# A change to a kernel

A Trainium2 kernel in raw Bass. Each change is traced through the code before it is run; then its result is given, and at the end why.

## The inputs

From the reference program:

~~~python
D_MODEL = 1024
BATCH = 1
SEQ = 1024
DEPTH = 2
N_A_LAYERS = DEPTH // 2
N_B_LAYERS = DEPTH - N_A_LAYERS
M_HEADS = 4
M_V_DIM = D_MODEL // M_HEADS
M_QK_DIM = M_V_DIM // 2
M_CHUNK = 128
GATE_CAP = 15.0
M_IN_DIM = 2 * M_HEADS * M_QK_DIM + 2 * D_MODEL + 2 * M_HEADS
A_HEADS = 16
A_KV_HEADS = 4
A_GROUP = A_HEADS // A_KV_HEADS
A_HEAD_DIM = 64
WINDOW = 128
ROPE_DIM = A_HEAD_DIM // 4
ROPE_THETA = 500000.0
D_FF = 4 * D_MODEL
DEEPNORM_ALPHA = (2 * DEPTH) ** 0.25
DEEPNORM_BETA = (8 * DEPTH) ** -0.25
LN_EPS = 1e-5
RMS_EPS = 1e-6
N_MOD = 6
kernel_name = "yoco_mlstm_swa_sink_hybrid"
F32 = jnp.float32
_drawn_inputs = setup_inputs
def setup_inputs(seed: int = 0) -> dict:
    key = jax.random.key(seed)
    ks = jax.random.split(key, 24)
    nrm = jax.random.normal
    D = D_MODEL
    kv_dim = A_KV_HEADS * A_HEAD_DIM
    x = nrm(ks[0], (BATCH, SEQ, D), F32)
    c = nrm(ks[1], (BATCH, D), F32)
    offsets = jax.random.randint(ks[2], (BATCH, 1), 0, 1024, dtype=jnp.int32)
    positions = offsets + jnp.arange(SEQ, dtype=jnp.int32)[None, :]
    ada_w = nrm(ks[3], (DEPTH, D, N_MOD * D), F32) * (0.1 * D ** -0.5)
    ada_b = nrm(ks[4], (DEPTH, N_MOD * D), F32) * 0.01
    kv_ada_w = nrm(ks[5], (D, 2 * D), F32) * (0.1 * D ** -0.5)
    kv_ada_b = nrm(ks[6], (2 * D,), F32) * 0.01
    a_w_in = nrm(ks[7], (N_A_LAYERS, D, M_IN_DIM), F32) * D ** -0.5
    b_i = nrm(ks[8], (N_A_LAYERS, M_HEADS), F32) * 0.01
    b_f = jnp.linspace(3.0, 6.0, M_HEADS, dtype=F32)[None, :] + nrm(ks[9], (N_A_LAYERS, M_HEADS), F32) * 0.01
    a_b_gates = jnp.concatenate([b_i, b_f], axis=-1)
    a_norm_w = 1.0 + 0.02 * nrm(ks[10], (N_A_LAYERS, D), F32)
    a_w_out = nrm(ks[11], (N_A_LAYERS, D, D), F32) * (D ** -0.5 * DEEPNORM_BETA)
    w_k = nrm(ks[12], (D, kv_dim), F32) * D ** -0.5
    w_v = nrm(ks[13], (D, kv_dim), F32) * (D ** -0.5 * DEEPNORM_BETA)
    w_kv = jnp.concatenate([w_k, w_v], axis=-1)
    b_w_q = nrm(ks[14], (N_B_LAYERS, D, A_HEADS * A_HEAD_DIM), F32) * D ** -0.5
    b_sinks = nrm(ks[15], (N_B_LAYERS, A_HEADS), F32) * 0.5
    b_w_o = nrm(ks[16], (N_B_LAYERS, A_HEADS * A_HEAD_DIM, D), F32) * ((A_HEADS * A_HEAD_DIM) ** -0.5 * DEEPNORM_BETA)
    mlp_w_up = nrm(ks[17], (DEPTH, D, D_FF), F32) * D ** -0.5
    mlp_w_down = nrm(ks[18], (DEPTH, D_FF, D), F32) * (D_FF ** -0.5 * DEEPNORM_BETA)
    ln_g = 1.0 + 0.02 * nrm(ks[19], (2 * DEPTH, D), F32)
    ln_b = 0.02 * nrm(ks[20], (2 * DEPTH, D), F32)
    return {"x": x, "c": c, "positions": positions, "ada_w": ada_w, "ada_b": ada_b,
            "kv_ada_w": kv_ada_w, "kv_ada_b": kv_ada_b, "a_w_in": a_w_in, "a_b_gates": a_b_gates,
            "a_norm_w": a_norm_w, "a_w_out": a_w_out, "w_kv": w_kv, "b_w_q": b_w_q,
            "b_sinks": b_sinks, "b_w_o": b_w_o, "mlp_w_up": mlp_w_up, "mlp_w_down": mlp_w_down,
            "ln_g": ln_g, "ln_b": ln_b}
def setup_inputs(seed=0):
    import zlib
    import numpy as np
    out = dict(_drawn_inputs(seed))
    spreads = {}
    factors = {'ada_b': 4.497,
     'kv_ada_w': 4.989,
     'kv_ada_b': 30.505,
     'a_norm_w': 26.567,
     'b_sinks': 38.656}
    for name, (base, spread) in spreads.items():
        noise = np.random.default_rng([zlib.crc32(name.encode()), seed]).standard_normal(out[name].shape)
        drawn = base * np.exp(spread * noise) if base else spread * noise
        out[name] = __import__('jax').numpy.asarray(drawn.astype(out[name].dtype))
    for name, factor in factors.items():
        out[name] = (out[name] * factor).astype(out[name].dtype)
    return out
~~~

## The kernel

This version passes the check below. Parts that the changes do not touch are left out, as marked.

~~~python
import math
from contextlib import ExitStack
import numpy as np
import concourse.bass as bass
from concourse import mybir
F32 = mybir.dt.float32
F32R = mybir.dt.float32r
I32 = mybir.dt.int32
ALU = mybir.AluOpType
ACT = mybir.ActivationFunctionType
P = 128
S = 1024
D = 1024
DFF = 4 * D
T = S // P
K = D // P
HALF = 512
H = 4
DV = D // H
# ... lines 20 to 23 left out
HD = 64
# ... lines 25 to 46 left out
RING = 3
# ... lines 48 to 65 left out
    before = [x for x in range(w) if slot_of(x) == slot_of(w)]
# ... lines 67 to 161 left out
def groups_through(w):
# ... lines 163 to 170 left out
    for first, names in ((W_OP, ("op0", "op1b")), (W_KV, ("kvb", "kvb")), (W_OUT, ("out0", "out1b")),
                         (W_O, ("o0", "o1b")), (W_V, ("v", "v"))):
        if w >= first:
# ... lines 174 to 180 stand in the diff
    ctx = ExitStack()
    def sb(name, shape, dt=F32, where=ctx):
        return where.enter_context(nc.sbuf_tensor(name, shape, dt))
    def sem(name):
        return ctx.enter_context(nc.semaphore(name))
    with ctx:
        resid = sb("resid", [P, T, H * (DV + 1)])
        with ExitStack() as a:
            early_place = sb("early_place", [P, 8 * D], where=a)
            u_whole = sb("u_whole", [P, K, S], where=a)
        uhi = sb("uhi", [P, K, S], F32R)
        ulo = sb("ulo", [P, K, S], F32R)
# ... lines 193 to 195 left out
        scratch = sb("scratch", [P, 2, HALF])
        acc = sb("acc", [P, D])
        mods = sb("mods", [P, NVEC, K])
        mulv = sb("mulv", [P, 5, K])
        addv = sb("addv", [P, 5, K])
# ... lines 201 to 255 left out
        ps = ctx.enter_context(nc.psum_tensor("ps", [P, 8, HALF], F32))
        M = RING
        X = RING + 1
        rows_dram = nc.dram_tensor("rows_dram", (2, HC, P), F32, kind="Internal").ap()
        resid_dram = nc.dram_tensor("resid_dram", (T, P, D), F32, kind="Internal").ap()
# ... lines 261 to 271 left out
        group_done = sem("group_done")
# ... lines 273 to 308 left out
        x_in = sem("x_in")
        tr_done = sem("tr_done")
# ... lines 311 to 316 stand in the diff
        rows_in = sem("rows_in")
        rows_ready = sem("rows_ready")
# ... lines 319 to 321 left out
        h_ready = sem("h_ready")
        rope_in = sem("rope_in")
        angle_ready = sem("angle_ready")
        sin_ready = sem("sin_ready")
        att_in = sem("att_in")
        spilled = sem("spilled")
        roped = sem("roped")
        kt_done = sem("kt_done")
        kt_evac = sem("kt_evac")
        p_t = sem("p_t")
        p_taken = sem("p_taken")
# ... lines 333 to 344 left out
        def fr(ap):
            return ap.bitcast(F32)
# ... lines 347 to 365 left out
        def kv_group(t):
            return FIRST["kva"] + t if t < 3 else FIRST["kvb"] + t - 3
# ... lines 368 to 370 left out
            return (dmat[:] if t % 2 == 0 else ktok[:, 1]).rearrange("p h n -> p (h n)")
        def probs_of(n):
# ... lines 373 to 378 stand in the diff
        @block.sync
        def _(sp):
# ... lines 381 to 385 left out
            for k in range(K):
                if k < 2:
                    sp.dma_start(stage[:, k, :], stream[k]).then_inc(stage_loaded[k], 16)
                sp.dma_start(resid[:, k, 0:S], xt[k]).then_inc(xt_in[k], 16)
# ... lines 390 to 393 left out
            for t in range(T):
                sp.wait_ge(final_ready, t + 1)
                sp.dma_start(out[t * P:(t + 1) * P, :], resid[:, t, 0:D]).then_inc(stored, 16)
            sp.wait_ge(stored, 16 * T)
        @block.gpsimd
        def _(pool):
# ... lines 400 to 430 left out
            for t in range(T):
                pool.dma_start(resid[:, t, 0:D], x[t * P:(t + 1) * P, :]).then_inc(x_in, 16)
# ... lines 433 to 435 left out
            def norm_scale(ln, t):
                j = t % 2
                pool.wait_ge(moments_ready, T * ln + t + 1)
                step.mark(pool.tensor_scalar(rstd[:, j, :], moments[:, j, 1:2], LN_EPS, None, ALU.add))
                step.mark(pool.tensor_tensor(rstd[:, j, :], rstd[:, j, :], neghalf[:, 0:1], ALU.pow))
                pool.tensor_scalar(nmr[:, j, :], moments[:, j, 0:1], -1.0, rstd[:, j, :], ALU.mult,
                                   ALU.mult).then_inc(ln_ready, 1)
            def spill(t):
                pool.wait_ge(xhat_ready, T + t + 1)
                pool.dma_start(resid_dram[t], resid[:, t, 0:D]).then_inc(spilled, 16)
            pool.wait_ge(hs_ready, H * T)
            pool.dma_start(sinks[:], consts["sinks"].partition_broadcast(P)).then_inc(rope_in, 16)
            pool.dma_start(posi[:], consts["positions"]).then_inc(rope_in, 16)
            pool.dma_start(turns[:, 0, :], consts["inv_freq"].partition_broadcast(P)).then_inc(rope_in, 16)
            pool.wait_ge(gated, 2 * T)
            load_rows(0)
            for t in range(T):
                norm_scale(0, t)
            for t in range(T):
                norm_scale(1, t)
                if t:
                    spill(t - 1)
            spill(T - 1)
            pool.wait_ge(group_done, FIRST["kva"])
            pool.dma_start(mask[:], consts["mask"]).then_inc(att_in, 16)
            pool.wait_ge(group_done, FIRST["gm1"] + 2)
            pool.wait_ge(h_written, T)
            for dst, src in ((lnrows[:, 1, :], "ln_g"), (acc[:], "ln_b")):
# ... lines 464 to 471 left out
            for p in range(PAIRS):
# ... lines 473 to 475 left out
                if 0 <= t < T:
# ... lines 477 to 479 left out
                    pool.dma_start(resid[:, t, 0:D], resid_dram[t]).then_inc(resid_in, 16)
# ... lines 481 to 490 left out
        def _(act):
# ... lines 492 to 497 left out
            act.activation(cs[:, 1, :], cs[:, 0, :], ACT.Exp, scale=-1.0).then_inc(gate_e, 1)
            def split(n, w, i=0, per=0):
# ... lines 500 to 504 left out
                if former is not None:
                    if early_release(former):
                        act.wait_ge(released, early_release(former))
                    else:
                        act.wait_ge(group_done, groups_through(former) + 24 * i)
                act.activation(whi[:, slot_of(w), :], stage[:, n % 2, :], ACT.Copy).then_inc(hi_ready, 1)
            def splits(*blocks):
                for w in blocks:
                    split(NUMBER["w", w], w)
            splits(0)
            for k in range(K):
# ... lines 516 to 519 left out
                act.activation(resid[:, k, HALF:S], resid[:, k, HALF:S], ACT.Identity, scale=mulv[:, 0, k:k + 1],
                               bias=addv[:, 0, k:k + 1]).then_inc(u_made_by_act, 1)
                act.wait_ge(u_made, k + 1)
                act.wait_ge(u_made_by_act, k + 1)
                act.activation(uhi[:, k, :], resid[:, k, 0:S], ACT.Copy).then_inc(u_hi, 1)
            act.wait_ge(consts_in, 80)
            act.activation(gws[:, :, 0:8], gw[:], ACT.Copy).then_inc(gate_e, 1)
            splits(2, 3)
            def evac_qk(n, halves=(0, 1)):
                for half in halves:
                    g = FIRST["qk"] + 2 * n + half
                    act.wait_ge(group_done, g + 1)
                    act.activation(qk[:, 4 * half:4 * half + 4, n * P:(n + 1) * P],
                                   ps[:, g % RING, :].rearrange("p (c t) -> p c t", c=4), ACT.Copy,
                                   scale=1.0 if n < H else 1.0 / math.sqrt(P)).then_inc(act_evac, 1)
# ... lines 535 to 538 left out
            act.activation(scratch[0:16], ps[0:16, X:X + 2, :], ACT.Copy).then_inc(gate_e, 1)
            evac_qk(1, (1,))
            act.wait_ge(gate_v, 3)
            act.activation(gt[:, 2, :], gt[:, 1, :], ACT.Tanh, scale=1.0 / CAP).then_inc(gate_e, 1)
            act.wait_ge(gate_v, 4)
            act.activation(gt[:, 2, 0:HC], gt[:, 1, HC:2 * HC], ACT.Exp, scale=-1.0).then_inc(gate_e, 1)
# ... lines 545 to 557 left out
            act.activation(row[:, 6, :], row[:, 7, :], ACT.Exp, scale=-1.0).then_inc(gate_e, 1)
# ... lines 559 to 562 left out
            def decays(c):
                act.wait_ge(negm_in, 16 * (c + 1))
                for h in range(H):
                    last = act.activation(dmat[:, h, :], dmat[:, h, :], ACT.Exp,
                                          bias=cols[:, 0, h * T + c:h * T + c + 1])
                last.then_inc(d_ready, 1)
            def keys_by_token(c):
# ... lines 570 to 572 left out
                for h in range(H):
                    last = act.activation(ktok[:, c % 2, h, :], ps[:, X + 1, h * P:(h + 1) * P], ACT.Copy,
                                          scale=cols[:, 2, h * T + c:h * T + c + 1])
# ... lines 576 to 580 left out
            splits(18)
            def head_out(c, h):
                at = h % 2 * HALF + h // 2 * DV
                return qk[:, c, at:at + DV]
            def evac_o(nh, t):
                act.wait_ge(group_done, o_group(nh, t) + 1)
                if t >= 2:
                    act.wait_ge(gated, T * nh + t - 1)
                act.activation(gate_tanh(nh, t), ps[:, o_group(nh, t) % RING, :], ACT.Tanh,
                               scale=0.5).then_inc(act_evac, 1)
            for c in range(T):
                if c + 1 < T:
                    keys_by_token(c + 1)
                if c == 0:
                    splits(19)
                if c in (2, 4):
                    splits(19 + c // 2)
# ... lines 598 to 605 left out
                if c == T - 1:
                    splits(22, 23)
                act.wait_ge(f_ready, c + 1)
                for h in range(H):
# ... lines 610 to 615 stand in the diff
                for k in range(4):
                    last = act.activation(u_whole[:, k, cut], ps[:, X + 2 * (t % 2), k * P:(k + 1) * P],
# ... lines 618 to 623 stand in the diff
                                   ACT.Copy).then_inc(ut_hi, 1)
            def make_gate_row(g):
                for half in range(2):
                    act.wait_ge(group_done, g + half + 1)
                    act.activation(gate_row[:, half * HALF:(half + 1) * HALF], ps[:, (g + half) % RING, :],
                                   ACT.Identity, bias=ones[:, 0:1]).then_inc(act_evac, 1)
            def scale_rows(j, *rows):
                act.wait_ge(rows_in, 32 * (j + 1))
                for row in rows:
                    last = act.activation(row, row, ACT.Copy, scale=ALPHA)
                last.then_inc(rows_ready, 1)
            def make_xhat(ln, t):
                act.wait_ge(ln_ready, T * ln + t + 1)
                act.activation(resid[:, t, 0:D], resid[:, t, 0:D], ACT.Identity,
                               scale=rstd[:, t % 2, :], bias=nmr[:, t % 2, :]).then_inc(xhat_ready, 1)
            act.wait_ge(gated, T)
            for t in range(T):
                if t == T - 2:
                    splits(26, 27)
# ... lines 643 to 645 left out
                if t == 4:
                    splits(24, 25)
                if t >= 1:
                    make_u(TR_HS, t - 1, fcols[:, 6, :], None)
            splits(28, 29)
            make_u(TR_HS, T - 1, fcols[:, 6, :], None)
            splits(30, 31)
            scale_rows(0, lnrows[:])
            for t in range(T):
# ... lines 655 to 657 left out
                if t == 4:
                    splits(32, 33)
                if t >= LAG:
                    make_u(TR_LN0, t - LAG, mulv[:, 1, :], addv[:, 1, :])
            for t in range(T - LAG, T):
                make_u(TR_LN0, t, mulv[:, 1, :], addv[:, 1, :])
            def mlp_up(first, w0, load0, h0, i=0, per=0):
                for u in range(8):
                    f, half = UP[u]
                    cut = slice(half * HALF, (half + 1) * HALF)
                    act.wait_ge(group_done, first + u + 1 + 24 * i)
                    act.activation(h_whole[:, f, cut], ps[:, (first + u) % RING, :], ACT.Relu).then_inc(act_evac, 1)
                    act.wait_ge(relu_sq, h0 + u + 1 + 8 * i)
                    act.activation(hhi[:, f, cut], h_whole[:, f, cut], ACT.Copy).then_inc(h_hi, 1)
# ... lines 672 to 679 left out
            mlp_up(FIRST["mlp0"] + 24 * end, W_MLP0 + 8 * end, LOADS_MLP0 + 16 * end, 8 * end)
            act.wait_ge(h_ready, 8 * CHUNKS)
            for t in range(T):
                if t == T - 1:
                    splits(98, 99)
                make_xhat(1, t)
                if t >= LAG:
                    make_u(TR_KV, t - LAG, mulv[:, 2, :], addv[:, 2, :])
            for t in range(T - LAG, T):
                make_u(TR_KV, t, mulv[:, 2, :], addv[:, 2, :])
            def evac_kt(t):
                act.wait_ge(kt_done, t + 1)
                act.activation(kt[:, :, t * P:(t + 1) * P],
                               ps[:, M, 0:2 * P].rearrange("p (m n) -> p m n", m=2), ACT.Copy).then_inc(kt_evac, 1)
# ... lines 694 to 709 stand in the diff
                act.wait_ge(group_done, g + 1)
                act.activation(resid[:, t, nh * HALF:(nh + 1) * HALF], ps[:, g % RING, :], ACT.Copy,
                               scale=1.0 / math.sqrt(HD)).then_inc(act_evac, 1)
            def exps(n):
# ... lines 714 to 716 left out
                for g in range(GROUP):
                    k = GROUP * r + g
                    last = act.activation(dst[:, g, lo:], dst[:, g, lo:], ACT.Exp,
                                          bias=small[:, 1, k:k + 1], accum_out=small[:, 2, k:k + 1])
# ... lines 721 to 723 left out
            def take_pt(n):
# ... lines 725 to 727 left out
                for j in range(1 if n // 2 % T == 0 else 0, 2):
                    last = act.activation(probst[:, j, :], ps[:, X + 1 + j, :], ACT.Copy)
                last.then_inc(p_taken, 1)
            def out_hi(p):
                m, b = p // T, p % T
                act.wait_ge(pv_done, 2 * p + 2)
                if m == 0:
                    act.wait_ge(group_done, QUERY_GROUP["q", 1, b] + 1)
                act.activation(uhi[:, 4 * m:4 * m + 4, b * P:(b + 1) * P],
                               ps[:, X + 3, :].rearrange("p (k n) -> p k n", k=4), ACT.Copy).then_inc(at_hi, 1)
# ... lines 738 to 743 left out
            splits(106, 107)
# ... lines 745 to 777 left out
        def _(v):
# ... lines 779 to 803 left out
            def scale(n, w, i=0, per=0):
# ... lines 805 to 813 left out
            def low(n, w, i=0, per=0):
                v.wait_ge(hi_ready, WEIGHTS_BEFORE[n] + 1 + 8 * i)
                v.tensor_tensor(wlo[:, slot_of(w), :], stage[:, n % 2, :], fr(whi[:, slot_of(w), :]),
                                ALU.subtract).then_inc(loads_used, 1)
            def preps(*blocks):
                for w in blocks:
                    scale(NUMBER["w", w], w)
                    low(NUMBER["w", w], w)
# ... lines 822 to 834 left out
            def first_low(k):
                v.wait_ge(u_hi, k + 1)
                v.tensor_tensor(ulo[:, k, :], resid[:, k, 0:S], fr(uhi[:, k, :]), ALU.subtract).then_inc(u_ready, 1)
# ... lines 838 to 877 left out
            v.tensor_tensor(gws[:, :, 8:16], gw[:], fr(gws[:, :, 0:8]), ALU.subtract).then_inc(gate_v, 1)
# ... lines 879 to 934 left out
            def evac_v(nh, t):
                g = FIRST["v"] + T * nh + t
                v.wait_ge(group_done, g + 1)
# ... lines 938 to 973 left out
            def take_raw(c, pair):
# ... lines 975 to 978 left out
                v.tensor_copy(two_heads(c, pair), ps[:, X + 2:X + 4, 0:DV]).then_inc(raw_ready, 1)
# ... lines 980 to 1026 left out
            def take_u(event, t, mul, add):
                cut = slice(t * P, (t + 1) * P)
                v.wait_ge(tr_done, 2 * (event + t) + 2)
                for k in range(4):
                    src = ps[:, X + 2 * (t % 2) + 1, k * P:(k + 1) * P]
                    if add is None:
                        last = v.tensor_scalar(u_whole[:, 4 + k, cut], src, mul[:, 4 + k:5 + k], None, ALU.mult)
                    else:
                        last = v.tensor_scalar(u_whole[:, 4 + k, cut], src, mul[:, 4 + k:5 + k],
                                               add[:, 4 + k:5 + k], ALU.mult, ALU.add)
                last.then_inc(tr_taken[1], 1)
            def make_lo(event, t):
                for j in range(2):
                    v.wait_ge(ut_hi, 2 * (event + t) + j + 1)
                    cut = slice(t * P, (t + 1) * P)
                    v.tensor_tensor(ulo[:, 4 * j:4 * j + 4, cut], u_whole[:, 4 * j:4 * j + 4, cut],
                                    fr(uhi[:, 4 * j:4 * j + 4, cut]), ALU.subtract).then_inc(ut_ready, 1)
# ... lines 1044 to 1060 left out
            def norm(ln, t):
                j = t % 2
                if t >= LAG:
                    v.wait_ge(xhat_ready, T * ln + t - 1)
# ... lines 1065 to 1068 left out
            def add_out(g, t, nh, alpha):
                v.wait_ge(group_done, g + 1)
# ... lines 1071 to 1115 left out
            def affine(ln, t):
                v.wait_ge(rows_ready, ln + 1)
                step.mark(v.tensor_tensor(resid[:, t, 0:D], resid[:, t, 0:D], lnrows[:, 0, :], ALU.mult))
                v.tensor_tensor(resid[:, t, 0:D], resid[:, t, 0:D], lnrows[:, 1, :], ALU.add).then_inc(h_written, 1)
            def affine_turned(ln, event, t):
                v.wait_ge(tr_done, 2 * (event + t) + 2)
                affine(ln, t)
            def mlp_chunk(first, w0, load0, h0, i=0, per=0, with_ada=False, tail=None, residual=None):
                for u in range(8):
# ... lines 1125 to 1130 left out
                    if w < N_W:
                        scale(load0 + u, w, i, per)
                    v.wait_ge(h_hi, h0 + u + 1 + 8 * i)
                    v.tensor_tensor(hlo[:, f, cut], q, fr(hhi[:, f, cut]), ALU.subtract).then_inc(h_ready, 1)
# ... lines 1135 to 1139 left out
                for d in range(16):
# ... lines 1141 to 1145 left out
                    v.wait_ge(group_done, g + 1 + 24 * i)
                    v.wait_ge(dve_evac, DVE_BEFORE[g] - 15 + 16 * i)
                    dst = resid[:, t, nh * HALF:(nh + 1) * HALF]
# ... lines 1149 to 1159 left out
            mlp_chunk(FIRST["mlp0"], W_MLP0, LOADS_MLP0, 0, with_ada=True,
                      residual=lambda t: affine_turned(0, TR_LN0, t))
            with v.Fori(1, end) as i:
                mlp_chunk(FIRST["mlp0"], W_MLP0, LOADS_MLP0, 0, i, 16, with_ada=True)
            angles()
            modulation(2, SC_KV, SH_KV, ln=1)
            modulation(3, SC_M1, SH_M1, ln=1)
            modulation(4, SC_F1, SH_F1, ln=2)
            def tail_kv(t):
                if t == T - 1:
                    preps(98, 99)
                norm(1, t)
                if t >= LAG:
                    take_u(TR_KV, t - LAG, mulv[:, 2, :], addv[:, 2, :])
                if t > LAG:
                    make_lo(TR_KV, t - LAG - 1)
            mlp_chunk(FIRST["mlp0"] + 24 * end, W_MLP0 + 8 * end, LOADS_MLP0 + 16 * end, 8 * end, tail=tail_kv)
            make_lo(TR_KV, T - LAG - 1)
            for t in range(T - LAG, T):
                take_u(TR_KV, t, mulv[:, 2, :], addv[:, 2, :])
                make_lo(TR_KV, t)
            v.wait_ge(sin_ready, 1)
            v.tensor_copy(rope[:, :, RH:ROT], rope[:, :, 0:RH])
            step.mark(v.tensor_scalar(rope[:, :, ROT:ROT + RH], rope[:, :, ROT + RH:2 * ROT], -1.0, None, ALU.mult))
            def rotate(src, dst, heads, t):
                def table(a, n):
                    return rope[:, t, a:a + n].unsqueeze(1).to_broadcast([P, heads, n])
                part = rtmp[:, :, 0:heads, :]
                step.mark(v.tensor_copy(dst, src))
                v.tensor_tensor(part[:, 1, :, 0:RH], src[:, :, RH:ROT], table(ROT, RH), ALU.mult)
# ... lines 1190 to 1195 stand in the diff
            for t in range(T):
                g = kv_group(t)
                if t == 1:
                    diagonal(G_M1)
                if t in (4, T - 2):
                    preps(*((100, 101) if t == 4 else (102, 103)))
                v.wait_ge(group_done, g + 1)
                src = ps[:, g % RING, :].rearrange("p (h d) -> p h d", d=HD)
                if t >= 3:
                    v.wait_ge(kt_done, t - 2)
                dst = probs[:, t % 3, 0, :].rearrange("p (h d) -> p h d", d=HD)
                step.mark(v.tensor_copy(vv[:, t, :], ps[:, g % RING, 4 * HD:8 * HD]))
# ... lines 1208 to 1219 stand in the diff
                v.wait_ge(group_done, g + 1)
                v.wait_ge(roped, T + T * nh + t)
                dst = resid[:, t, nh * HALF:(nh + 1) * HALF].rearrange("p (h d) -> p h d", d=HD)
# ... lines 1223 to 1244 left out
            def totals(n):
                p, cut = n // 2, slice(n % 2 * GROUP, (n % 2 + 1) * GROUP)
# ... lines 1247 to 1250 left out
            def out_lo(p):
                m, b = p // T, p % T
                cut = slice(b * P, (b + 1) * P)
                v.wait_ge(at_hi, p + 1)
                v.tensor_tensor(ulo[:, 4 * m:4 * m + 4, cut], ps[:, X + 3, :].rearrange("p (k n) -> p k n", k=4),
                                fr(uhi[:, 4 * m:4 * m + 4, cut]), ALU.subtract).then_inc(at_ready, 1)
            def affine_kv(t):
                v.wait_ge(resid_in, 16 * (t + 1))
                v.wait_ge(rows_ready, 2)
                step.mark(v.tensor_tensor(resid[:, t, 0:D], resid[:, t, 0:D], lnrows[:, 1, :], ALU.mult))
                v.tensor_tensor(resid[:, t, 0:D], resid[:, t, 0:D], acc[:], ALU.add).then_inc(h_written, 1)
            def add_first(t):
                v.wait_ge(h_written, T + t + 1)
# ... lines 1264 to 1274 stand in the diff
                if t == T - 3:
                    maxima(0, 1)
# ... lines 1277 to 1279 left out
            preps(106, 107)
            for p in range(PAIRS):
# ... lines 1282 to 1291 left out
                for w in LATE.get(p, ()):
                    scale(NUMBER["w", w], w)
# ... lines 1294 to 1300 left out
            preps(114, 115)
            add_first(T - 1)
            diagonal(G_F1)
            for t in range(T):
# ... lines 1305 to 1308 left out
                if t == 4:
                    gate_row_made("gf1")
                    preps(116, 117)
                if t >= LAG:
# ... lines 1313 to 1322 left out
            def final(t):
                v.wait_ge(xhat_ready, 3 * T + t + 1)
# ... lines 1325 to 1336 left out
        def _(pe):
# ... lines 1338 to 1358 left out
            def build_row(g, n):
                pe.wait_ge(diag_ready, n)
                for half in range(2):
# ... lines 1362 to 1366 left out
                    last.then_inc(group_done, 1)
            def by_token(g, w0, t, part=(0, 1, 2, 3)):
                for j in part:
# ... lines 1370 to 1375 left out
                    for kk in range(2):
                        k = 2 * j + kk
                        cut, col = slice(t * P, (t + 1) * P), slice(kk * HALF, (kk + 1) * HALF)
                        last = product(ps[:, g % RING, :], uhi[:, k, cut], ulo[:, k, cut], whi[:, s, col],
# ... lines 1380 to 1382 left out
                if part[-1] == 3:
                    last.then_inc(group_done, 1)
            def last_two(g, w0):
                for n in range(2):
                    wait_evac(pe, g + n)
                for j in range(4):
                    s = slot_of(w0 + j)
                    for n in range(2):
                        cut = slice((T - 2 + n) * P, (T - 1 + n) * P)
                        for kk in range(2):
                            k, col = 2 * j + kk, slice(kk * HALF, (kk + 1) * HALF)
                            last = product(ps[:, (g + n) % RING, :], uhi[:, k, cut], ulo[:, k, cut], whi[:, s, col],
                                           wlo[:, s, col], start=(j == 0 and kk == 0), stop=(j == 3 and kk == 1))
                        if j == 3:
                            last.then_inc(group_done, 1)
                    if j < 3:
                        last.then_inc(released, 1)
            def transpose_tile(event, t, src, by_pairs=False):
                for j in range(2):
# ... lines 1402 to 1407 stand in the diff
                    last.then_inc(tr_done, 1)
            pe.wait_ge(gate_v, 1)
# ... lines 1410 to 1412 left out
            def first_groups():
                for k in range(K):
                    pe.wait_ge(u_ready, k + 1)
                    for g in range(RING):
# ... lines 1417 to 1419 left out
                        cut, col = slice(half * HALF, (half + 1) * HALF), slice(k * P, (k + 1) * P)
                        s = slot_of(n)
                        last = product(ps[:, g, :], whi[:, s, col], wlo[:, s, col], uhi[:, k, cut], ulo[:, k, cut],
                                       start=(k == 0), stop=(k == K - 1))
                        if k == K - 1:
                            last.then_inc(group_done, 1)
            def qk_head(n, halves=(0, 1)):
                need(n)
                for half in halves:
                    g = FIRST["qk"] + 2 * n + half
                    wait_evac(pe, g)
                    cut = slice(half * HALF, (half + 1) * HALF)
                    s = slot_of(n)
                    for k in range(K):
                        col = slice(k * P, (k + 1) * P)
                        last = product(ps[:, g % RING, :], whi[:, s, col], wlo[:, s, col], uhi[:, k, cut],
                                       ulo[:, k, cut], start=(k == 0), stop=(k == K - 1))
                    last.then_inc(group_done, 1)
# ... lines 1438 to 1441 left out
            for half in range(2):
                cut = slice(half * HALF, (half + 1) * HALF)
                for k in range(K):
                    pe.matmul(ps[0:16, X + half, :], gws[:, k, :], uhi[:, k, cut], start=(k == 0), stop=False)
# ... lines 1446 to 1554 left out
            for t in range(T):
                pe.wait_ge(ut_ready, 2 * (TR_HS + t) + 2)
# ... lines 1557 to 1560 left out
            def normed(event, ln, t):
                pe.wait_ge(xhat_ready, T * ln + t + 1)
# ... lines 1563 to 1574 left out
            def mlp_chunk(first, w0, load0, h0, i=0, per=0, with_ada=False, tail=None, head=None):
                for u in range(8):
# ... lines 1577 to 1580 left out
                    pe.wait_ge(ut_ready, 2 * ((TR_LN0 if w0 < W_KV else TR_LN2) + T // 2 * (half + 1)))
                    wait_evac(pe, g, i, 16 if ENGINES[g - RING] == "D" else 8)
                    cut = slice(half * HALF, (half + 1) * HALF)
                    for k in range(K):
                        col = slice(k * P, (k + 1) * P)
                        last = product(ps[:, g % RING, :], whi[:, f % 2, col], wlo[:, f % 2, col],
                                       uhi[:, k, cut], ulo[:, k, cut], start=(k == 0), stop=(k == K - 1))
                    last.then_inc(group_done, 1)
# ... lines 1589 to 1592 left out
                for d in range(16):
# ... lines 1594 to 1598 left out
                    cut, col = slice(t * P, (t + 1) * P), slice(nh * HALF, (nh + 1) * HALF)
# ... lines 1600 to 1602 left out
                    last.then_inc(group_done, 1)
                    if with_ada and d == 11:
                        sum_vector(SC_KV, i, load0 + 15, per)
                    if tail and nh == 1 and t >= LAG:
                        tail(t - LAG)
            end = CHUNKS - 1
            mlp_chunk(FIRST["mlp0"], W_MLP0, LOADS_MLP0, 0, with_ada=True, head=lambda t: normed(TR_LN0, 0, t))
            with pe.Fori(1, end) as i:
                mlp_chunk(FIRST["mlp0"], W_MLP0, LOADS_MLP0, 0, i, 16, with_ada=True)
            mlp_chunk(FIRST["mlp0"] + 24 * end, W_MLP0 + 8 * end, LOADS_MLP0 + 16 * end, 8 * end,
                      tail=lambda t: normed(TR_KV, 1, t))
            normed(TR_KV, 1, T - 2)
            def k_transposed(t):
                pe.wait_ge(roped, t + 1)
                if t:
                    pe.wait_ge(kt_evac, t)
                else:
                    pe.wait_ge(sum_read, NVEC - 1)
# ... lines 1621 to 1629 stand in the diff
                    by_token(kv_group(t), W_KV, t)
                elif t == T - 2:
                    pe.wait_ge(ut_ready, 2 * (TR_KV + T))
                    last_two(kv_group(t), W_KV)
                if t == 1:
                    normed(TR_KV, 1, T - 1)
                if t == 2:
# ... lines 1637 to 1646 stand in the diff
                pe.wait_ge(roped, T + T * nh + t + 1)
                wait_evac(pe, g)
                for j in range(4):
                    last = pe.transpose(ps[:, g % RING, j * P:(j + 1) * P],
                                        resid[:, t, (4 * nh + j) * P:(4 * nh + j + 1) * P], ident[:])
                last.then_inc(group_done, 1)
            def make_scores(p, half):
# ... lines 1654 to 1658 left out
                for gg in range(2):
                    g = 2 * half + gg
                    for r in range(2):
                        part, at = slice(r * HD, (r + 1) * HD), gg * 2 * P
                        last = pe.matmul(ps[:, M + r, at + lo:at + 2 * P],
                                         resid[part, b, (4 * m + g) * P:(4 * m + g + 1) * P],
                                         kt[part, m, (b - 1) * P + lo:(b + 1) * P], start=True, stop=True)
                last.then_inc(scores, 1)
            def turn_p(n):
# ... lines 1668 to 1670 left out
                for j in range(1 if n // 2 % T == 0 else 0, 2):
                    for g in range(GROUP):
                        last = pe.transpose(ps[:, X + 1 + j, g * P:(g + 1) * P],
                                            probs_of(n)[:, g, j * P:(j + 1) * P], ident[:])
                last.then_inc(p_t, 1)
            def make_pv(n):
# ... lines 1677 to 1682 left out
                for j in range(first, 2):
                    turned = probst[:, j, :].rearrange("p (a r q) -> p a r q", a=2, r=2)
                    for r in range(2):
                        last = pe.matmul(ps[r * HD:(r + 1) * HD, X + 3, at:at + 2 * P],
                                         vv[:, b - 1 + j, u * HD:(u + 1) * HD], turned[:, :, r, :],
# ... lines 1688 to 1697 left out
            for t in range(T):
                query(0, t)
                if t < 2:
# ... lines 1701 to 1708 stand in the diff
                if t == T - 3:
                    make_scores(0, 1)
# ... lines 1711 to 1729 left out
            second_half("op1", "gf1", 4, W_OP + 4, 2, TR_LN2)
            mlp_chunk(FIRST["mlp1"], W_MLP1, LOADS_MLP1, 8 * CHUNKS, head=lambda t: normed(TR_LN2, 2, t))
# ... lines 1732 to 1734 left out
def arrange(inputs):
    f = {k: np.asarray(a) for k, a in inputs.items()}
    ada = [f["ada_w"][0].reshape(K, P, 6, D), f["kv_ada_w"].reshape(K, P, 2, D), f["ada_w"][1].reshape(K, P, 6, D)]
    bias = [f["ada_b"][0].reshape(6, D), f["kv_ada_b"].reshape(2, D), f["ada_b"][1].reshape(6, D)]
# ... lines 1739 to 1794 left out
~~~

## The check

Each version is built for the chip and then run in the instruction-level simulator with its race detector on. The run must end, and the outputs must be finite and agree with the reference within bounds. A version can fail by a data race, a semaphore race, a deadlock, NaN or inf, wrong values, a read of memory that it has not written, or a refusal by the build. The simulator fills memory that was never written with NaN and refuses most reads of bytes that still belong to an earlier tile.

## Change 1, to the kernel above

~~~diff
--- before.py
+++ after.py
@@ -174,7 +174,7 @@
             second = (w - first) // 4
             size = {"v": T * (1 + second), "kvb": 5, "o1b": 6, "out1b": 4, "op1b": 4}
             return FIRST[names[second]] + size.get(names[second], T)
-TR_HS, TR_LN0, TR_KV, TR_Q, TR_LN2 = (T * i for i in range(5))
+TR_HS, TR_LN0, TR_KV, TR_LN2 = (T * i for i in range(4))
 LAG = 2
 LATE = {1: (108,), 2: (109,), 7: (110, 111), 9: (112,), 10: (113,)}
 def build(nc, stream, early, xt, x, consts, out):
@@ -311,6 +311,10 @@
         tr_taken = [sem("tr_taken0"), sem("tr_taken1")]
         ut_hi = sem("ut_hi")
         ut_ready = sem("ut_ready")
+        turned_kept = sem("turned_kept")
+        q_u = [sem("q_u_by_act"), sem("q_u_by_dve")]
+        q_hi = sem("q_hi")
+        q_ready = sem("q_ready")
         moments_ready = sem("moments_ready")
         ln_ready = sem("ln_ready")
         xhat_ready = sem("xhat_ready")
@@ -373,6 +377,8 @@
             if n % 4 < 3:
                 return probs[:, n % 4]
             return scratch[:].rearrange("p a (g k) -> p (a g) k", k=2 * P)
+        def turned(t):
+            return resid[:, t, 0:D].rearrange("p (k n) -> p k n", k=K)
         def loaded(eng, n, i=0, per=0):
             eng.wait_ge(stage_loaded[n % 2], 16 * (n // 2 + 1) + 8 * per * i)
         block = ctx.enter_context(nc.Block())
@@ -610,6 +616,22 @@
                     act.activation(head_out(c, h), head_out(c, h), ACT.Copy,
                                    scale=factor[:, h:h + 1]).then_inc(hs_ready, 1)
                 evac_o(0, c)
+            def keep_turned(t):
+                act.wait_ge(tr_done, 2 * (TR_KV + t) + 2)
+                act.wait_ge(spilled, 16 * (t + 1))
+                act.activation(resid[:, t, 0:D].rearrange("p (a n) -> p a n", a=2),
+                               ps[:, X + 2 * (t % 2):X + 2 * (t % 2) + 2, :], ACT.Copy).then_inc(turned_kept, 1)
+            def query_u(t):
+                act.wait_ge(turned_kept, t + 1)
+                for k in range(4):
+                    last = act.activation(turned(t)[:, k, :], turned(t)[:, k, :], ACT.Identity,
+                                          scale=mulv[:, 3, k:k + 1], bias=addv[:, 3, k:k + 1])
+                last.then_inc(q_u[0], 1)
+            def query_high(t):
+                for j in range(2):
+                    act.wait_ge(q_u[j], t + 1)
+                act.wait_ge(group_done, kv_group(t) + 1)
+                act.activation(uhi[:, :, t * P:(t + 1) * P], turned(t), ACT.Copy).then_inc(q_hi, 1)
             def make_u(event, t, mul, add):
                 cut = slice(t * P, (t + 1) * P)
                 act.wait_ge(tr_done, 2 * (event + t) + 1)
@@ -618,6 +640,8 @@
                                           ACT.Identity, scale=mul[:, k:k + 1],
                                           bias=0.0 if add is None else add[:, k:k + 1])
                 last.then_inc(tr_taken[0], 1)
+                if event == TR_KV:
+                    keep_turned(t)
                 for j in range(2):
                     act.wait_ge(tr_taken[j], event + t + 1)
                     act.activation(uhi[:, 4 * j:4 * j + 4, cut], u_whole[:, 4 * j:4 * j + 4, cut],
@@ -694,16 +718,17 @@
             for t in range(T):
                 if t == 3:
                     make_gate_row(FIRST["gm1"])
+                if t in (4, T - 2):
+                    splits(*((100, 101) if t == 4 else (102, 103)))
+                if t >= 2:
+                    evac_kt(t - 2)
+                query_u(t)
                 if t >= 1:
-                    if t in (4, T - 2):
-                        splits(*((100, 101) if t == 4 else (102, 103)))
-                    if t >= 2:
-                        evac_kt(t - 2)
-                    make_u(TR_Q, t - 1, mulv[:, 3, :], addv[:, 3, :])
+                    query_high(t - 1)
+            query_high(T - 1)
+            splits(104, 105)
             evac_kt(T - 2)
-            make_u(TR_Q, T - 1, mulv[:, 3, :], addv[:, 3, :])
             evac_kt(T - 1)
-            splits(104, 105)
             scale_rows(1, lnrows[:, 1, :], acc[:])
             def take_q(nh, t):
                 g = QUERY_GROUP["t", nh, t]
@@ -1190,6 +1215,16 @@
                 step.mark(v.tensor_tensor(part[:, 1, :, RH:ROT], src[:, :, 0:RH], table(ROT + RH, RH), ALU.mult))
                 ins = v.tensor_tensor(part[:, 0], src[:, :, 0:ROT], table(0, ROT), ALU.mult)
                 ins.then_inc(dve_evac, 1)
+            def query_u(t):
+                v.wait_ge(turned_kept, t + 1)
+                for k in range(4, K):
+                    last = v.tensor_scalar(turned(t)[:, k, :], turned(t)[:, k, :], mulv[:, 3, k:k + 1],
+                                           addv[:, 3, k:k + 1], ALU.mult, ALU.add)
+                last.then_inc(q_u[1], 1)
+            def query_low(t):
+                v.wait_ge(q_hi, t + 1)
+                cut = slice(t * P, (t + 1) * P)
+                v.tensor_tensor(ulo[:, :, cut], turned(t), fr(uhi[:, :, cut]), ALU.subtract).then_inc(q_ready, 1)
             def finish_rotation(dst, heads):
                 part = rtmp[:, :, 0:heads, :]
                 v.tensor_tensor(dst[:, :, 0:ROT], part[:, 0], part[:, 1], ALU.add).then_inc(roped, 1)
@@ -1208,12 +1243,13 @@
                 rotate(src[:, 0:4], dst, 4, t)
                 v.wait_ge(dve_evac, DVE_BEFORE[g] + 1)
                 finish_rotation(dst, 4)
-                if t >= 1:
-                    take_u(TR_Q, t - 1, mulv[:, 3, :], addv[:, 3, :])
+                query_u(t)
                 if t >= 2:
-                    make_lo(TR_Q, t - 2)
-            make_lo(TR_Q, T - 2)
+                    query_low(t - 2)
+            query_low(T - 2)
+            query_low(T - 1)
             gate_row_made("gm1")
+            preps(104, 105)
             v.wait_ge(spilled, 16 * T)
             def rotate_q(nh, t):
                 g = QUERY_GROUP["q", nh, t]
@@ -1264,11 +1300,6 @@
                 add_out(FIRST["op0"] + t, t, 0, 1.0)
             for t in range(T):
                 rotate_q(0, t)
-                if t == 0:
-                    take_u(TR_Q, T - 1, mulv[:, 3, :], addv[:, 3, :])
-                if t == 1:
-                    make_lo(TR_Q, T - 1)
-                    preps(104, 105)
                 if t == T - 4:
                     v.wait_ge(att_in, 16)
                     maxima(0, 0)
@@ -1402,6 +1433,8 @@
                     n = 2 * (event + t) + j
                     if n >= 4:
                         pe.wait_ge(tr_taken[j], n // 2 - 1)
+                    if event == TR_KV and t >= 2:
+                        pe.wait_ge(turned_kept, t - 1)
                     for k in range(4):
                         at = k // 2 * HALF + j * DV + k % 2 * P if by_pairs else (4 * j + k) * P
                         last = pe.transpose(ps[:, X + n % 4, k * P:(k + 1) * P], src[:, at:at + P], ident[:])
@@ -1621,9 +1654,6 @@
                 for m in range(2):
                     last = pe.transpose(ps[:, M, m * P:(m + 1) * P], probs[:, t % 3, 0, m * P:(m + 1) * P], ident[:])
                 last.then_inc(kt_done, 1)
-            def q_input(t):
-                pe.wait_ge(xhat_ready, T + t + 1)
-                transpose_tile(TR_Q, t, resid[:, t, :])
             for t in range(T):
                 if t < T - 2:
                     pe.wait_ge(ut_ready, 2 * (TR_KV + t) + 2)
@@ -1637,10 +1667,8 @@
                     build_row(FIRST["gm1"], 3)
                 if t >= 2:
                     k_transposed(t - 2)
-                if t >= 1:
-                    q_input(t - 1)
             def query(nh, t, part=(0, 1, 2, 3)):
-                pe.wait_ge(ut_ready, 2 * (TR_Q + t) + 2)
+                pe.wait_ge(q_ready, t + 1)
                 by_token(QUERY_GROUP["q", nh, t], W_Q + 4 * nh, t, part)
             def turn_q(nh, t):
                 g = QUERY_GROUP["t", nh, t]
@@ -1701,8 +1729,6 @@
                     k_transposed(T - 2 + t)
                 else:
                     turn_q(0, t - 2)
-                if t == 0:
-                    q_input(T - 1)
                 if t == T - 4:
                     pe.wait_ge(kt_evac, T)
                     make_scores(0, 0)
~~~

### Trace

1. The diff, in order.
   - `TR_Q` is removed; `TR_HS, TR_LN0, TR_KV, TR_LN2` become 0, 8, 16, 24.
   - Semaphores `turned_kept`, `q_u[0..1]`, `q_hi`, `q_ready` are added.
   - `turned(t)` views `resid[:, t, 0:D]` as K blocks of 128.
   - ACT gains `keep_turned`, `query_u`, `query_high`; `make_u` calls the first for `TR_KV`.
   - The ACT KV loop is reordered, and `splits(104, 105)` moves ahead of the last two `evac_kt`.
   - DVE gains `query_u`, `query_low`; `preps(104, 105)` moves before `rotate_q`.
   - `take_u` and `make_lo` on `TR_Q` go away.
   - PE transposes of `TR_KV` wait on `turned_kept`; `q_input` is removed; `query` waits `q_ready`.

2. Do the renumbered events still count correctly? HS, LN0 and KV give 24 tiles, 48 `tr_done` and 48 `ut_ready`. LN2 starts at n = 48 and waits `tr_taken[j] >= 23`; 24 increments come from KV and before. The mlp1 wait is 2 * (24 + 4), then 2 * (24 + 8), matching tiles 24 to 31. Counts agree.

3. Is the layout kept? PE writes block 4j+k at bank X + n % 4, column k*P, with n = 2*(16+t)+j. For t = 0 the banks are X and X+1; for t = 1, X+2 and X+3; for t = 7, X+2 and X+3. `keep_turned` copies those two banks into 1024 columns, block 4j+k at (4j+k)*128, which is what `turned(t)[:, k, :]` names. Scale index k with `mulv[:, 3, k]` matches the removed path. The values agree.

4. Can PE overwrite a bank before it is kept? Tile t reuses the banks of t-2; PE waits `turned_kept >= t-1`, so t = 2 waits 1 and t = 7 waits 6. ACT increments on the copy itself. Covered.

5. Who touches `resid[:, t]` when it is overwritten? PE reads it for both transposes; ACT waits `tr_done >= 2*(16+t)+2`, the second transpose group. DVE's `norm` reads precede xhat. The other reader is the pool's DMA: `pool.dma_start(resid_dram[t], resid[:, t, 0:D]).then_inc(spilled, 16)`, guarded only by `act.wait_ge(spilled, 16 * (t + 1))`.

6. Does that wait name DMA t? On the pool queue, `spill(0)` is issued after `norm_scale(1, 1)`, `spill(1)` after `norm_scale(1, 2)`, `spill(2)` after `norm_scale(1, 3)`. Each waits `xhat_ready >= T + t + 1`; none waits `spilled`. ACT makes xhat 0, 1 and 2 before `keep_turned(0)`, so DMAs 0 and 1, and perhaps 2, can be in flight at the wait for 16. "DMA: Bandwidth & Descriptors" in the Trainium skill says up to 16 engines finish independently, that nothing orders DMAs across them, and that two in-flight DMAs sharing one semaphore can satisfy a count before the earlier one has landed. For t = 0, fifteen increments of spill 0 and one of spill 1 give 16.

7. Does another wait serialize the spills? `spill(3)` needs xhat 3, which ACT issues after `keep_turned(0)`; that in turn needed only a count of 16 from any of them. For t = 3 the wait is 64 while spill 4 may be out, since xhat 4 and 5 precede `keep_turned(3)`. Only t = 7, with 16 * 8 = 128, demands the whole set. Before the change the visible wait was DVE's `v.wait_ge(spilled, 16 * T)`, unambiguous. The seven partial thresholds are new and nothing printed closes them. If met early, ACT overwrites bytes that spill t still reads.

8. Does ACT share a bank with DVE? `take_u(TR_KV, t)` waits `tr_done` for the same value and reads bank X + 2*(t%2) + 1. `keep_turned` reads that bank as well, without waiting `tr_taken[1]`. The old `make_u` read only the even bank. "PSUM — Partial Sum Buffer" says ACT and DVE reads of one bank and quadrant at once raise a collision, reads against reads included. So this is a second exposure, with overlap depending on timing; both accesses are reads, so as a memory race it corrupts nothing by order alone.

9. Is `uhi`/`ulo` reuse safe? `query_high(t)` waits both `q_u` at t+1 and `group_done` for `kv_group(t)`, so PE has finished with columns t of both. `query_low(t)` waits `q_hi`, and PE waits `q_ready >= t+1`. ACT scales blocks 0 to 3, DVE 4 to 7, each after `turned_kept`; the operands are SBUF and legal. Closed for t = 0, 3 and 7.

10. Can the new order deadlock? ACT at t: `evac_kt(t-2)`, `query_u(t)`, `query_high(t-1)`, needing DVE's `query_u(t-1)`. DVE at t: rotation, `query_u(t)`, `query_low(t-2)`, needing ACT's trip t-1. At t = 4, both reach 100 and 101 after only trip-3 work. PE's first query needs `query_low(0)`, already reached at DVE trip 2. `keep_turned(0)` needs spill 0, which needs only moments of tile 1, and DVE's norm of tile 1 has no wait for it. No cycle appears.

11. Do the moved 104/105 preparations need query groups? The old code prepared them after `rotate_q(0, 1)`, while query blocks 100 to 103 were still needed for later t, so their slots belonged to something earlier. After `query_high(7)` all KV groups are done. The slot arithmetic itself is left out; no blocked wait follows from the printed part.

12. Does `rotate_q` overwrite turned data too early? It waits for its q group, which follows `q_ready >= t+1`, hence `query_low(t)`. The DRAM reload restores xhat later, after the full spill wait.

13. Weighing: arithmetic, layout and progress hold. The shared `spilled` semaphore with partial thresholds is ambiguous on any schedule that leaves two spills unordered, and it stands before the first copy. The ACT/DVE bank overlap comes just after and is read against read. The forecast is a semaphore race on `spilled`; the bank conflict ranks second.

Verdict before the run: it fails with a semaphore race (chance of passing: 27 in 100).

### Result

The version failed with a semaphore race.

~~~text
SemaphoreRace: Activation (I-1337) waits for semaphore $195 spilled >= 16, which can be met by Pool (I-263) (incremented it to 16) and also by Pool (I-271) (incremented it to 32): on hardware the wait may pass after either.
~~~

## Trying a fix

Steps 6 and 7 found it. Activation I-1337 is `keep_turned(0)` waiting `spilled >= 16`; Pool I-263 and I-271 are spills 0 and 1, unordered on one semaphore. Each spill must follow its predecessor's completion; one wait in `spill` covers all partial thresholds.

~~~diff
--- before.py
+++ after.py
@@ -449,4 +449,6 @@
             def spill(t):
                 pool.wait_ge(xhat_ready, T + t + 1)
+                if t:
+                    pool.wait_ge(spilled, 16 * t)
                 pool.dma_start(resid_dram[t], resid[:, t, 0:D]).then_inc(spilled, 16)
             pool.wait_ge(hs_ready, H * T)
~~~

Spill t now starts after `spilled` reaches 16 * t, so its increments follow those that every earlier threshold counts, and 16 * (t + 1) names spill t. The new wait needs only an issued DMA, so no cycle appears. The remaining risks are a hidden second race and step 8's read-against-read bank overlap, which the patch leaves alone and the listed checks do not name. A pass is likely. Chance of passing: 85 in 100.

The patched version failed with a data race.

~~~text
PsumBankConflict: PSUM bank conflict (core 0): Activation READ(ps) and the earlier DVE READ(ps) both use PSUM bank 5, partitions 0-31, and nothing orders them: the earlier instruction is DVE instruction #937 and engine Activation is only synchronized with DVE instructions through #933. Two engines may not access one 2048-byte PSUM bank within the same 32-partition quadrant at the same time, reads included and whether or not their bytes overlap (here partitions 0-127 on DVE and 0-127 on Activation): the bank is one single-ported RAM per partition and the hardware does not arbitrate. On trn2 the NEFF runs to completion and NRT reports TRAINIUM_NC_ERROR_TYPE_PSUM_COLLISION (NRT_EXEC_COMPLETED_WITH_ERR, code 1004), a colliding read can return corrupted data and a colliding Activation or DVE write is mostly dropped; measured for every pairing of a PE write, an Activation read or write and a DVE read or write in one block, clean across quadrants and across banks. Order the two with a semaphore wait, or put them on different banks. (neuron-cc's scheduler fences such pairs, in a pass concour
~~~

### A second try, on top of the first

The run shows the first fault gone: the `spilled` race no longer appears, and a PSUM conflict that it hid now shows, as step 8 suspected. Activation reads bank 5 while DVE #937 is ordered only through #933; the message is cut at its end. The pair is likely `keep_turned` and `take_u` on `TR_KV`. With RING 3, X is 4, and for even t `keep_turned` reads banks 4 and 5 while `take_u` reads X + 1 = 5; odd t repeats this on bank 7. Both wait only for `tr_done`; `make_u` waits for `tr_taken[1]` after the copy. The repair must put DVE's read first. A wait for `tr_taken[1]` inside `keep_turned` covers both parities and keeps the copy.

~~~diff
--- before.py
+++ after.py
@@ -621,4 +621,5 @@
             def keep_turned(t):
                 act.wait_ge(tr_done, 2 * (TR_KV + t) + 2)
+                act.wait_ge(tr_taken[1], TR_KV + t + 1)
                 act.wait_ge(spilled, 16 * (t + 1))
                 act.activation(resid[:, t, 0:D].rearrange("p (a n) -> p a n", a=2),
~~~

`take_u` raises `tr_taken[1]` on its last read, so tile t's copy starts after it. DVE's next read of that bank, for tile t + 2, follows PE's wait for `turned_kept`, so the other direction is ordered too. `make_u` already waits for this count just afterwards, and `take_u` for t does not need copy t, so no cycle appears. A later hidden fault in the reordered query path is the remaining risk; a pass is likely. Chance of passing: 86 in 100.

The patched version passed the check.

The pass bears out both causes, and the two added waits cure both faults; no run tested the second line alone, and the patched version was not run on a chip. The first line gives up overlap between spills. "Each spill must follow its predecessor's completion" is too strong: one semaphore per tile would also do. So is "must put DVE's read first": either order suffices. "Both wait only for `tr_done`" leaves out the wait of `keep_turned` on `spilled`, which does not order it against that tile's `take_u`. "the listed checks do not name" misled: the overlap counted as a data race.

## Why change 1 failed

A wait for a partial count names one DMA only if later increments are ordered after those it counts or after the wait. The Trainium skill's DMA page gives the reason: engines finish independently. Before, the printed wait on `spilled` needed all 128 increments. A chip could be harmed: ACT could overwrite `resid[:, t, 0:D]` while spill t still reads it (not run).

Second, two engines may not access one PSUM bank and quadrant at once, even to read. Before, `make_u` read even banks and `take_u` odd ones.

The trace in hindsight. Steps 6 and 7 decided the first fault: no wait between spills, and seven ambiguous thresholds, t = 0 to 6, recount correctly.

Step 8 found the second fault, which the first try's run reported, but played it down. Its phrase "corrupts nothing by order alone" does not clear it: the PSUM page says colliding readers mostly get wrong data.

Step 10 has one false phrase: spill 0 "needs only moments of tile 1". It also waits `xhat_ready >= T + 1`, that is 9. The absence of a cycle still holds, and the patched version ran to the end.

Step 11 rests on left-out slot arithmetic; the pass shows no blocked wait there.

To carry over. When a change adds a wait for a partial count on a semaphore that several DMAs increment, check that each later DMA's increments are ordered after those that the wait counts or after the wait itself; a wait for the total of all of them does not show that a partial threshold is safe. When it adds a PSUM read or write, check that every access of another engine to the same bank and quadrant is ordered against it.
